# A change to a kernel

A Trainium2 kernel in raw Bass. Each change is traced through the code before it is run; then its result is given, and at the end why.

## The inputs

From the reference program:

~~~python
D_MODEL = 2048
BATCH = 1
SEQ = 512
DEPTH = 1
DEC_BATCH = 1
DEC_SEQ = 32
PAST_LEN = 512
CHUNK = 64
CONV_DIM = D_MODEL // 2
CONV_WIDTH = 31
GLA_HEADS = 4
GLA_DK = D_MODEL // 16
GLA_DV = D_MODEL // 8
GLA_RANK = 16
GLA_TAU = 16.0
QK_DIM = GLA_HEADS * GLA_DK
V_DIM = GLA_HEADS * GLA_DV
IN_COLS = 2 * CONV_DIM + 2 * QK_DIM + 2 * V_DIM + GLA_RANK
PEER_HEADS = 8
PEER_NKEYS = 128
PEER_TOPK = 16
PEER_DKEY = 256
PEER_BLOCK = 128
N_EXPERTS = PEER_NKEYS * PEER_NKEYS
LN_EPS = 1e-5
ALPHA = (2.0 * DEPTH) ** 0.25
BETA = (8.0 * DEPTH) ** -0.25
kernel_name = 'hymba_conformer_gla_peer_stream'
_drawn_inputs = setup_inputs
def setup_inputs(seed: int = 0) -> dict:
    key = jax.random.key(seed)
    ks = jax.random.split(key, 24)
    nrm = lambda i, shape, s: jax.random.normal(ks[i], shape, jnp.float32) * s
    dsc = D_MODEL ** -0.5
    w_in = jnp.concatenate([
        nrm(0, (DEPTH, D_MODEL, CONV_DIM), dsc * BETA),
        nrm(1, (DEPTH, D_MODEL, CONV_DIM), dsc),
        nrm(2, (DEPTH, D_MODEL, 2 * QK_DIM), dsc),
        nrm(3, (DEPTH, D_MODEL, V_DIM), dsc * BETA),
        nrm(4, (DEPTH, D_MODEL, V_DIM + GLA_RANK), dsc),
    ], axis=-1)
    return {
        'x_prompt': nrm(5, (BATCH, SEQ, D_MODEL), 1.0),
        'x_sample': nrm(6, (DEC_BATCH, DEC_SEQ, D_MODEL), 1.0),
        'state_conv': nrm(7, (DEPTH, DEC_BATCH, CONV_WIDTH - 1, CONV_DIM), 0.5),
        'state_gla': nrm(8, (DEPTH, DEC_BATCH, GLA_HEADS, GLA_DK, GLA_DV), 0.5),
        'w_in': w_in,
        'conv_w': nrm(9, (DEPTH, CONV_WIDTH, CONV_DIM), CONV_WIDTH ** -0.5),
        'conv_b': nrm(10, (DEPTH, CONV_DIM), 0.02),
        'conv_ln_g': 1.0 + nrm(11, (DEPTH, CONV_DIM), 0.02),
        'conv_ln_b': nrm(12, (DEPTH, CONV_DIM), 0.02),
        'gla_gate_w': nrm(13, (DEPTH, GLA_RANK, QK_DIM), GLA_RANK ** -0.5),
        'gla_gate_b': 1.0 + nrm(14, (DEPTH, QK_DIM), 0.1),
        'gla_norm_g': 1.0 + nrm(15, (DEPTH, V_DIM), 0.02),
        'w_out': nrm(16, (DEPTH, D_MODEL, D_MODEL), dsc * BETA),
        'ln1_g': 1.0 + nrm(17, (DEPTH, D_MODEL), 0.02),
        'ln1_b': nrm(18, (DEPTH, D_MODEL), 0.02),
        'peer_w_query': nrm(19, (DEPTH, D_MODEL, PEER_HEADS * PEER_DKEY), dsc),
        'peer_sub_keys': nrm(20, (DEPTH, PEER_HEADS, 2, PEER_NKEYS, PEER_DKEY // 2), (PEER_DKEY // 2) ** -0.5),
        'peer_u': nrm(21, (DEPTH, N_EXPERTS, D_MODEL), dsc),
        'peer_v': nrm(22, (DEPTH, N_EXPERTS, D_MODEL), BETA),
        'ln2_g': 1.0 + nrm(23, (DEPTH, D_MODEL), 0.02),
        'ln2_b': jax.random.normal(jax.random.fold_in(key, 99), (DEPTH, D_MODEL), jnp.float32) * 0.02,
    }
def setup_inputs(seed=0):
    import zlib
    import numpy as np
    out = dict(_drawn_inputs(seed))
    spreads = {}
    factors = {'conv_ln_g': 3.089,
     'conv_ln_b': 3.152,
     'gla_norm_g': 3.164,
     'ln2_g': 2.882,
     'ln2_b': 2.846}
    for name, (base, spread) in spreads.items():
        noise = np.random.default_rng([zlib.crc32(name.encode()), seed]).standard_normal(out[name].shape)
        drawn = base * np.exp(spread * noise) if base else spread * noise
        out[name] = __import__('jax').numpy.asarray(drawn.astype(out[name].dtype))
    for name, factor in factors.items():
        out[name] = (out[name] * factor).astype(out[name].dtype)
    return out
~~~

## The kernel

This version passes the check below. Parts that the changes do not touch are left out, as marked.

~~~python
from contextlib import ExitStack
import numpy as np
import concourse.bass as bass
from concourse import mybir
from concourse.alu_op_type import AluOpType as ALU
F32 = mybir.dt.float32
F32R = mybir.dt.float32r
BF16 = mybir.dt.bfloat16
U32 = mybir.dt.uint32
I32 = mybir.dt.int32
ACT = mybir.ActivationFunctionType
AX = mybir.AxisListType.X
P = 128
TP, TS = 512, 32
T = TP + TS
# ... lines 16 to 18 left out
KT = D // P
# ... lines 20 to 22 left out
EXT = NPAD + TP + NPAD + TS
YL = EXT - NPAD
HEADS, DK, DV, RANK = 4, 128, 256, 16
TAU = 16.0
CH = 64
NC = TP // CH
PH, NKEY, TOPK = 8, 128, 16
TT = 5
# ... lines 31 to 48 stand in the diff
NP = (NKEY - KU) // 2
HK = KT // 2
def n_op(kind, i):
    if kind == 4:
        return 7 * i + 8 if i + 1 < NP else 7 * i + 6
    if i == 0:
        return (1, 2, 5, 6, 3, 7).index(kind)
# ... lines 56 to 64 left out
assert NOPS == 7 * NP and 2 * KU % 16 == 0 and NP % 2 == 0
# ... lines 66 to 77 left out
    def done(self, ins, sem):
        self.inc(ins, sem)
        self.eng.wait_ge(sem, self.value(sem))
# ... lines 81 to 87 left out
class _Loop:
# ... lines 89 to 93 left out
        self.before = dict(self.c.base)
        self.c.loops.append((reg, self.per))
        return reg
    def __exit__(self, *e):
        self.c.loops.pop()
        if e[0] is None:
            for name in set(self.c.base) | set(self.per):
                got = self.c.base.get(name, 0) - self.before.get(name, 0)
                assert got == self.per.get(name, 0), (name, got, self.per.get(name, 0))
                self.c.base[name] = self.before.get(name, 0) + self.n * got
        return self.fori.__exit__(*e)
def program(nc, xT, w_in, w_f, w_out, w_q, u_t, v_t, conv_state, conv_w, conv_vec, gla_state,
            gate_w, gate_b, norm_g, ln_vec, sub_keys, ident_in, iota_in, masks_in,
            y_out, conv_p, conv_s, gla_p, gla_s, g_dram, h_dram, yf_dram, hf_dram):
    ctx = ExitStack()
    with ctx:
        lo0 = -(-nc.sbuf_base // 32) * 32
        def at(name, shape, dt, off):
            return nc.alloc_sbuf_tensor_at(name, shape, dt, offset=lo0 + off)
        def sem(name):
            return ctx.enter_context(nc.semaphore(name))
        ROW = T * 4
        X0, X1 = 0, KT * ROW
        M0, M1 = 2 * KT * ROW, 3 * KT * ROW
        R0 = 4 * KT * ROW
        TILE = KT * P * 4
        C0 = R0 + 6 * TILE
        S0 = C0 + 2656
        xh = at("xh", [P, KT, T], F32R, X0)
        xl = at("xl", [P, KT, T], F32R, X1)
        r1 = at("r1", [P, KT, T], F32, X0)
        mh = at("mh", [P, KT, T], F32R, M0)
        ml = at("ml", [P, KT, T], F32R, M1)
        x_raw = at("x_raw", [P, KT, T], F32, M0)
# ... lines 128 to 130 left out
        ident = at("ident", [P, P], F32, C0)
# ... lines 132 to 138 left out
        z = at("z", [P, 6, T], F32, M0)
        bcum = at("bcum", [P, T], F32, M0 + 6 * ROW)
        keep = at("keep", [P, T], F32, M0 + 7 * ROW)
# ... lines 142 to 144 left out
        qe = [at(f"qe{u}", [P, T], F32, M0 + (14 + u) * ROW) for u in range(2)]
        ke = [at(f"ke{u}", [P, T], F32, M1 + (14 + u) * ROW) for u in range(2)]
        masks = at("masks", [CH, 7, CH], F32, S0)
        gw = at("gw", [RANK, HEADS, P], F32, S0 + 1792)
        flr = at("flr", [RANK, T], F32, S0 + 3840)
        vN = at("vN", [CH, NC + 1, DV], F32, S0 + 6016)
        scT = at("scT", [CH, NC + 1, CH], F32, S0 + 15232)
        dist1 = at("dist1", [P, T], F32, S0 + 17536)
        s_new = at("s_new", [P, DV], F32, S0 + 19712)
        cwt = at("cwt", [P, CT, CW], F32, S0 + 20768)
        dist = [dist0, dist1]
        stmp = at("stmp", [CH, NC + 1, CH], F32, M1 + 9216)
        hf = at("hf", [P, CT, T], F32, M1 + CT * ROW)
        E0 = M0 + CT * ROW
        ext = at("ext", [P, 2, EXT], F32, E0)
        csum1 = at("csum1", [P, T], F32, E0 + 2 * EXT * 4)
        csum2 = at("csum2", [P, T], F32, E0 + 2 * EXT * 4 + ROW)
        E1 = E0 + 2 * EXT * 4 + 2 * ROW
        cst = at("cst", [P, CT, NPAD], F32, E1)
        cpo = at("cpo", [P, 2, CT, NPAD], F32, E1 + CT * NPAD * 4)
        assert E1 + 3 * CT * NPAD * 4 <= M0 + 14 * ROW
        F0 = M1 + CT * ROW
# ... lines 167 to 170 left out
        sum1 = at("sum1", [P, T], F32, S0 + 9344)
        sum2 = at("sum2", [P, T], F32, S0 + 11520)
        sq = at("sq", [P, T], F32, S0 + 13696)
        tmp = [at(f"tmp{u}", [P, T], F32, S0 + 15872 + u * ROW) for u in range(2)]
        NX = 8
        x2t = [at(f"x2t{u}", [P, T], F32, S0 + u * ROW) for u in range(NX)]
        SC = 4
        qT = at("qT", [P, 2, T], F32, M0)
        skT = at("skT", [P, 2 * PH, P], F32, M0 + 2 * ROW)
        o = M1
        sc = at("sc", [P, SC, TT, P], F32, o); o += SC * TT * P * 4
# ... lines 182 to 186 left out
        si = at("si", [P, 2, TT, 16], U32, o); o += 640
        sif = at("sif", [P, 2, TT, 16], F32, o); o += 640
        bs = at("bs", [P, TT, 16], F32, o); o += 320
        pos = at("pos", [P, TT, 16], U32, o); o += 320
        pab = at("pab", [P, 2, TT, 16], U32, o); o += 640
        pabf = at("pabf", [P, 2, TT, 16], F32, o); o += 640
        assert o <= M1 + KT * ROW, o - M1
        picks = at("picks", [P, 3, TT, PH, 16], F32, S0)
        gsum = at("gsum", [P, TT * PH], F32, S0 + 7680)
# ... lines 196 to 221 stand in the diff
        assert M0 + 4 * ROW <= HG and HG + EG * ROWD <= M0 + 4 * ROW + 2 * HK * TH * 4
        y_sp = at("y_sp", [P, D], F32, HG + EG * ROWD)
        assert HG + EG * ROWD + D * 4 <= M1
        acc = at("acc", [P, KT, T], F32, M1)
        gt = at("gt", [P, EG, TD], F32, S0)
        hg = at("hg", [P, EG, TD], F32, HG)
        wt = at("wt", [P, 2, TD], F32, S0 + EG * ROWD)
        assert (EG + 2) * ROWD <= 15520
        fsum1 = at("fsum1", [P, T], F32, M0)
        fsum2 = at("fsum2", [P, T], F32, M0 + ROW)
        fsq = [at(f"fsq{u}", [P, T], F32, M0 + (2 + u) * ROW) for u in range(2)]
        XT = HK * TH * 4
        t1h, t1l, t2h = [at(n, [P, HK, TH], F32R, M0 + 4 * ROW + j * XT) for j, n in enumerate(("t1h", "t1l", "t2h"))]
        t2l, t4h, t4l = [at(n, [P, HK, TH], F32R, M1 + j * XT) for j, n in enumerate(("t2l", "t4h", "t4l"))]
        xt_raw = at("xt_raw", [P, HK, TH], F32, M1 + 3 * XT)
        wraw2 = at("wraw2", [P, KT, P], F32, M1 + 3 * XT)
        assert 4 * ROW + 3 * XT == KT * ROW and 4 * XT == KT * ROW
        ps = ctx.enter_context(nc.psum_tensor("ps", [P, 8, 512], F32))
        x_in = [sem(f"x_in{i}") for i in range(4)]
        consts_in, wf_in, keys_in = sem("consts_in"), sem("wf_in"), sem("sub_keys_in")
        w_in_s = [sem("w_slot0_in"), sem("w_slot1_in")]
# ... lines 243 to 246 left out
        dve, act = sem("dve_step"), sem("act_step")
# ... lines 248 to 269 left out
        q_out, s_mm, s_out, topk_s, gd_s, ge_s, picks_s = (
            sem("q_out"), sem("key_scores"), sem("key_scores_out"), sem("head_picked"), sem("gate_diff"),
            sem("gate_exp"), sem("picks_ready"))
        zero_set, g_zero, g_ids, g_put, pk_s = (
# ... lines 274 to 284 left out
        wp_s, wh_s = sem("w_pair_product"), sem("w_pair_hi")
        wp0_s, wh0_s, w0_s = sem("w_first_product"), sem("w_first_hi"), sem("w_first_ready")
        q_spread, rms_used = sem("deviation_spread"), sem("rms_used")
        n2_sq, n2_used, n2_st, n2_mm, n2_dve, n2_pool, n2_out, y_st = (
            sem("norm2_square"), sem("norm2_square_used"), sem("norm2_sums"), sem("norm2_mean_mm"),
            sem("norm2_by_dve"), sem("norm2_by_pool"), sem("norm2_out"), sem("y_stored"))
        POOL_K = range(2, KT, 3)
# ... lines 292 to 302 stand in the diff
        x2_dram = nc.dram_tensor("x2_scratch", (P, KT, T), F32, kind="Internal").ap()
        h_flat = h_dram.rearrange("n p u t -> (n p u t)")
        h_slots = h_flat[0:NKEY * P * SD]
        h_slot = h_slots.rearrange("(n u p t) -> n p u t", u=2, p=P, t=SD)
        h_elem = h_slots.rearrange("(a o) -> a o", o=1)
        h_dense = h_flat[NKEY * P * SD:].rearrange("(g p n u t) -> g n p u t", g=NG, p=P, u=2, t=TD)
        h_group = h_flat[NKEY * P * SD:].rearrange("(g p q) -> g p q", g=NG, p=P)
# ... lines 310 to 312 left out
        assert BLK * HEADS == A_OUT and 2 * HEADS == CT
        A_V = A_U + KU
        D0 = A_V
        halves = [slice(h * TH, (h + 1) * TH) for h in range(2)]
# ... lines 317 to 322 left out
        chunks = [(c, c * CH, CH) for c in range(NC)] + [(NC, TP, TS)]
# ... lines 324 to 330 left out
        def quarter(q):
            return slice(q * TQ, (q + 1) * TQ)
        def yd(u, d):
            return ps[:, 4 + 2 * u + d, 0:TD]
        KEEP = {0: 0, 1: 1, 2: 3}
        TURN = 2
        def f(ap):
            return ap.bitcast(F32)
        def raw(t, half):
            w = (wraw[:, 1], wraw[:, 0], wraw2[:])[t % 3]
            return w[:, half * HK:(half + 1) * HK]
        def op_part(w, q):
            return w[:, q // 2, (q % 2) * HK:(q % 2 + 1) * HK]
        def x_part(a, c, h):
            return a[:, c * HK:(c + 1) * HK, halves[h]]
# ... lines 346 to 356 left out
        def _(sp):
            def load(dst, src, s):
                sp.dma_start(dst, src).then_inc(s, 16)
            def tile(src, u):
                load(wraw[:, u], src, w_in_s[u])
# ... lines 362 to 369 left out
            for dst, src in ((ident, ident_in), (iota, iota_in), (cvec, conv_vec), (gb, gate_b), (ng, norm_g),
                             (lvec, ln_vec), (masks, masks_in), (gw, gate_w), (cwt, conv_w)):
                load(dst[:], src, consts_in)
            def stream(src, n0, i0, i1):
                s = pairs(src)
                with sp.Fori(0, i1 - i0) as i:
                    for u in range(2):
                        sp.wait_ge(wlo, i * 2 + (n0 + u - 1))
                        tile(s[bass.ds(i + i0, 1), u].rearrange("o p k c -> (o p) k c"), u)
            i_last = BLK * LAST // 2
            stream(w_in, 2, 1, i_last + 1)
            for i, p in enumerate((i_last + 2, i_last + 3, i_last + 1, i_last + 4)):
# ... lines 382 to 401 left out
            def v_rows_in(g, m):
                for d in range(2):
                    to = v_dst[g, m, d] if isinstance(g, int) else v_dst[bass.ds(g, 1), m, d].rearrange("o j e c -> (o j) e c")
                    fr = v_src[g, m, d] if isinstance(g, int) else v_src[bass.ds(g, 1), m, d].rearrange("o j e c -> (o j) e c")
# ... lines 406 to 423 left out
            def g_pair(g, q):
                a = g_rows[g] if isinstance(g, int) else g_rows[bass.ds(g, 1)].rearrange("o j e t -> (o j) e t")
                load(gt[:, 2 * q:2 * q + 2], a[:, 2 * q:2 * q + 2], g_in[q])
            def h_pair(g, q):
                a = h_dense[g, q] if isinstance(g, int) else h_dense[bass.ds(g, 1), q].rearrange("o p u t -> (o p) u t")
                load(hg[:, 2 * q:2 * q + 2], a, h_in[q])
            def v_tile_in(g, m):
                sp.wait_ge(dlo, g * EG + (A_V + m - 1 - D0))
                tile(vs[g, m] if isinstance(g, int) else vs[bass.ds(g, 1), m].rearrange("o p k c -> (o p) k c"), m % 2)
# ... lines 433 to 444 left out
            def acc_load(j):
                load(acc[:, 4 * j:4 * j + 4], x2_dram[:, 4 * j:4 * j + 4], acc_in[j])
# ... lines 447 to 455 left out
            for m in range(2, EG):
                v_tile_in(0, m)
                if m == 2:
                    for v in range(2):
                        sp.wait_ge(h_st[v], 32 * (NKEY // 4))
# ... lines 461 to 478 left out
            with sp.Fori(1, NG - 2) as g:
                v_group_in(g)
            v_group_in(NG - 2, True)
            for m in range(EG):
                v_tile_in(NG - 1, m)
            for k in range(0, KT, 2):
                sp.wait_ge(n2_out, k + 2)
                sp.dma_start(y_out[:, k:k + 2], acc[:, k:k + 2]).then_inc(y_st, 16)
            sp.wait_ge(y_st, 16 * (KT // 2))
        @block.gpsimd
        def _(pool):
            nc.gpsimd.memset(ones[:], 1.0).then_inc(ones_set, 1)
            def lo(n, u, freed):
# ... lines 492 to 494 left out
                for k in range(0, KT, 4):
                    part = slice(k, k + 4)
# ... lines 497 to 516 left out
            def column(a, x, s):
                return a[:, s:s + 1] if s < SLOTS else x[:, s - SLOTS:s - SLOTS + 1]
            def v_gather(s):
                if s >= 3:
                    pool.wait_ge(slot_s, s - 2)
                nc.gpsimd.indirect_dma_start(
                    gath[s % 3][:], None, v_rows,
                    bass.IndirectOffsetOnAxis(ap=column(s_ids, x_ids, s), axis=0)).then_inc(sv_in[s % 3], 16)
# ... lines 525 to 537 stand in the diff
                nc.gpsimd.indirect_dma_start(
                    g_elem, bass.IndirectOffsetOnAxis(ap=idx, axis=0), gate, None,
                    compute_op=ALU.add).then_inc(g_put, 16)
            for h in range(PH):
                if h:
                    pool.wait_ge(g_put, 16 * PUTS * h)
# ... lines 544 to 550 stand in the diff
            for v in range(2):
                pool.wait_ge(h_st[v], 32 * (NKEY // 4))
            for s in range(HB):
                h_gather(s)
            for s in range(ALL):
                v_gather(s)
                if s + HB < ALL:
                    h_gather(s + HB)
            pool.wait_ge(root_s, HEADS + 4)
            for i, k in enumerate(POOL_K):
                nc.gpsimd.tensor_tensor(acc[:, k], acc[:, k], fsum1[:], ALU.subtract).then_inc(n2_pool, 1)
                pool.wait_ge(n2_pool, 2 * i + 1)
                nc.gpsimd.tensor_tensor(acc[:, k], acc[:, k], fsum2[:], ALU.mult).then_inc(n2_pool, 1)
        @block.tensor
        def _(pe):
            mat = nc.tensor.matmul
            def job(u, n, ah, al, out, waits, first_k=None, ks=range(KT), begin=True, end=True):
                def product(w, m, k):
                    for h in range(2):
                        ins = mat(out[:, h], w[:, u, k], m[:, k, halves[h]],
# ... lines 571 to 589 left out
            for k in range(KT):
                if k % 4 == 0:
                    pe.wait_ge(x_in[k // 4], 16)
                for h in range(2):
                    ins = mat(ps[0:RANK, 4 + h, 0:TH], wf_raw[:, k], x_raw[:, k, halves[h]],
                              start=(k == 0), stop=(k == KT - 1))
            ins.then_inc(f_mm, 1)
            def mean_mm(s1, s2, b, wait, value, done):
                pe.wait_ge(wait, value)
                for j, s in enumerate((s1, s2)):
                    for i in range(2):
                        ins = mat(ps[:, b + 2 * j + i, 0:TH], ones[:], s[:, halves[i]], start=True, stop=True)
                ins.then_inc(done, 1)
            def quarter_sums(s, bank, j, first=True, last=True):
                for q in range(4):
                    ins = mat(ps[32 * q:32 * q + 32, bank, j * TQ:(j + 1) * TQ], ones[:, 0:32], s[:, quarter(q)],
                              start=first, stop=last)
                return ins
            def norm_mm(s1, s2, bank, wait, value, done):
# ... lines 609 to 611 left out
                for i in range(2):
                    ins = mat(yr(0)[:, i], ones[:], s1[:, halves[i]], start=True, stop=True)
                ins.then_inc(done, 1)
            def spread(dev, n, to):
                pe.wait_ge(root_s, n)
                for q in range(4):
                    ins = mat(to[:, q // 2, q % 2 * TQ:(q % 2 + 1) * TQ],
                              ident[:, 32 * q:32 * q + 1].to_broadcast([P, P]), dev, start=True, stop=True)
# ... lines 620 to 659 left out
            def gla(h):
# ... lines 661 to 710 left out
                mat(ps[:, 4, 0:DV], kdN[0:TS, NC], vN[0:TS, NC], start=True, stop=True).then_inc(p_mm, 1)
# ... lines 712 to 784 left out
            def key_scores(u, n):
                pe.wait_ge(q_out, n + 1)
                if not (isinstance(n, int) and n < 2):
                    pe.wait_ge(s_out, n - 1)
                for tt, (t0, m) in enumerate(TOPK_TILES):
                    o_ps = ps[0:m, 4 + 2 * u, tt * P:tt * P + P] if tt < 4 else ps[0:m, 5 + 2 * u, 0:P]
                    key = skT[:, n] if isinstance(n, int) else skT[:, bass.ds(n, 1)].rearrange("p o c -> p (o c)")
                    ins = mat(o_ps, qT[:, u, t0:t0 + m], key, start=True, stop=True)
# ... lines 793 to 811 left out
            def product(kind, ready, waits, bh, bl, q):
# ... lines 813 to 816 left out
                for k in range(HK):
                    for w, m in ((ah, bh), (ah, bl), (al, bh)):
                        ins = mat(bank(kind), w[:, k], m[:, k], start=(k == 0 and w is ah and m is bh),
                                  stop=(k == HK - 1 and w is al))
                ins.then_inc(prod, 1)
            def pair(i, first=False):
                n = [n_op(kind, 0) + 1 if first else i * 7 + j for j, kind in enumerate((1, 2, 4, 5, 6, 3, 7))]
# ... lines 824 to 837 left out
            pe.wait_ge(s_out, NQ)
# ... lines 839 to 842 left out
            def v_products(v, u, d, e, out, begin, end):
                for w, m in ((wh, Wh[v]), (wh, Wl[v]), (wl, Wh[v])):
                    ins = mat(out, w[:, u, d * EG + e], m[:, e],
                              start=(begin and e == 0 and w is wh and m is Wh[v]),
                              stop=(end and e == EG - 1 and w is wl))
                return ins
            def v_out(i, u, d):
                k = 2 * u + d if isinstance(i, int) and i == 0 else None
                return (ps[:, KEEP[k], 0:TD], True) if k in KEEP else (yd(u, d), False)
            def v_tile(g, v, i, u):
                pe.wait_ge(dlo, (g * EG + (A_V + u + 1 - D0)) + i * 2)
                pe.wait_ge(w_s, g * (EG // 2) + EG // 2)
                for d in range(2):
                    pe.wait_ge(y_add, g * KT + (i * 4 + (2 * u + d + 1)))
                    out, kept = v_out(i, u, d)
                    for e in range(EG):
                        ins = v_products(v, u, d, e, out, not kept or (isinstance(g, int) and g == 0),
                                         not kept or (isinstance(g, int) and g == NG - 1))
                    ins.then_inc(mm, 1)
            def v_tiles(g, v, i0):
                with pe.Fori(i0, EG // 2) as i:
                    for u in range(2):
                        v_tile(g, v, i, u)
            def v_group(g, v):
                for u in range(2):
                    v_tile(g, v, 0, u)
                v_tiles(g, v, 1)
# ... lines 870 to 878 left out
            v_tile(0, 0, 0, 1)
            v_tiles(0, 0, 1)
            v_group(1, 1)
            with pe.Fori(1, NG // 2 - 1) as g:
                for v in range(2):
                    v_group(g * 2 + v, v)
            pe.wait_ge(blk_sum, 7 * NP)
            for m in range(EG):
                v_tile(NG - 2, 0, m // 2, m % 2)
                if m < 4:
                    if m == 0:
                        pe.wait_ge(y_sp_s, 1)
                    else:
                        pe.wait_ge(y_sp_u, m)
                    for j in range(4):
# ... lines 894 to 907 stand in the diff
        @block.scalar
        def _(a):
            C = Counts(a)
            go = nc.scalar.activation
            def hi(n, u, freed):
                a.wait_ge(w_in_s[u], n * 8 + (16 - 8 * u))
                if freed is not None:
                    a.wait_ge(mm, freed)
                go(wh[:, u], wraw[:, u], ACT.Copy).then_inc(whi, 1)
            a.sem_inc(h_out, 2)
            for i in range(4):
                a.wait_ge(x_in[i], 16)
                go(xh[:, 4 * i:4 * i + 4], x_raw[:, 4 * i:4 * i + 4], ACT.Copy).then_inc(x_hi, 1)
# ... lines 921 to 923 left out
            go(parts(flr[:]), ps[0:RANK, 4:6, 0:TH], ACT.Copy).then_inc(f_out, 1)
# ... lines 925 to 958 left out
            def evict(h, j, rounds=True):
# ... lines 960 to 965 left out
                go(parts(z[:, j]), zr(j % 2), ACT.Silu if j >= 4 else ACT.Copy,
# ... lines 967 to 973 left out
            def gla(h):
# ... lines 975 to 1007 left out
                go(vN[:, 0:NC].rearrange("p (b c) v -> p b (c v)", c=2), ps[0:CH, 4:8, :], ACT.Copy).then_inc(vt_out, 1)
                a.wait_ge(vt_mm, 2 * h + 2)
                go(vN[0:TS, NC], ps[0:TS, 4, 0:DV], ACT.Copy).then_inc(vt_out, 1)
                a.wait_ge(kt_mm, h + 1)
                go(kdN[:, 0:NC].rearrange("p (b c) v -> p b (c v)", c=4), ps[0:CH, 4:6, :], ACT.Copy)
                go(kdN[0:TS, NC], ps[0:TS, 6, 0:P], ACT.Copy).then_inc(kt_out, 1)
# ... lines 1014 to 1027 left out
                for v in range(2):
                    go(z[:, 2 + v, 0:TP], ps[:, 4 + v, :], ACT.Copy)
                    go(ke[v][:, 0:TP], ps[:, 4 + v, :], ACT.Square)
                go(z[:, 2:4, TP:T], ps[:, 6, 0:2 * TS].rearrange("p (v t) -> p v t", v=2), ACT.Copy)
                for v in range(2):
                    ins = go(ke[v][:, TP:T], ps[:, 6, v * TS:(v + 1) * TS], ACT.Square)
                ins.then_inc(o_out, 1)
                if not nxt:
# ... lines 1036 to 1041 left out
                    for i in range(2):
                        r = slice(i * CT // 2, (i + 1) * CT // 2)
# ... lines 1044 to 1058 left out
            for i in range(0, CT, 2):
                if i == CT - 2:
                    a.wait_ge(head_out, HEADS)
                go(mh[:, CT + i:CT + i + 2], hf[:, i:i + 2], ACT.Copy).then_inc(mixh_s, 1)
            for c in range(CT + 1):
# ... lines 1064 to 1067 left out
                if c:
                    a.wait_ge(ysilu_s, c)
                    go(mh[:, c - 1], yf[:, c - 1], ACT.Copy).then_inc(mixh_s, 1)
            def mix_tile(i, t0, u):
# ... lines 1072 to 1075 left out
                go(sq[:], r1[:, bass.ds(i * 2 + (t0 + u), 1)].rearrange("p o t -> p (o t)"),
                   ACT.Square).then_inc(rsq_s, 1)
            with C.loop(NO // 4, {}) as i:
                for u in range(2):
                    mix_tile(i, 0, u)
                    a.wait_ge(zero_set, 1)
                    for j in range(2):
                        g = g_rows[bass.ds(i * 4 + (2 * u + j), 1)].rearrange("o j e t -> (o j) e t")
# ... lines 1084 to 1093 left out
            def x2_round(k):
                a.wait_ge(x2a_s, k + 1)
                go(xh[:, k], x2t[k % NX][:], ACT.Copy).then_inc(x2h_s, 1)
# ... lines 1097 to 1104 left out
            def q_evict(u, n, hi_next):
                a.wait_ge(mm, n + (A_Q + 1))
                if not (isinstance(n, int) and n < 2):
                    a.wait_ge(s_mm, n - 1)
                go(parts(qT[:, u]), zr(u), ACT.Copy).then_inc(q_out, 1)
                if hi_next:
                    hi(n + (A_Q + 2), u, None)
            def score_evict(n, slot, first=False):
                a.wait_ge(s_mm, n + 1)
# ... lines 1114 to 1120 stand in the diff
                    score_evict(n - 1, n - 1, True)
            with a.Fori(1, NQ // SC - 1) as i:
                for j in range(SC):
                    q_evict(j % 2, i * SC + j, True)
                    score_evict(i * SC + (j - 1), (j - 1) % SC)
            for n in range(NQ - SC, NQ):
                q_evict(n % 2, n, True)
# ... lines 1128 to 1134 left out
            def h_store(p):
                g, n, b = p // 4, p % 4, p % 2
                a.dma_start(h_dense[g, n], hb[:, b, :, 0:TD]).then_inc(h_st[b], 16)
                a.dma_start(h_slot[p], hb[:, b, :, TD:T]).then_inc(h_st[b], 16)
            def x_sum_hi(to, n):
                a.wait_ge(xt_s, n)
                go(to, xt_raw[:], ACT.Copy).then_inc(xt_hi, 1)
            def op_round(kind, i):
# ... lines 1143 to 1152 left out
                go(op_part(wh, q), op_src(kind, i), ACT.Copy).then_inc(op_hi, 1)
# ... lines 1154 to 1158 left out
            for n in range(KU):
# ... lines 1160 to 1172 left out
                if n == 13:
                    a.wait_ge(gd_s, 1)
                    go(picks[:, 0], picks[:, 0], ACT.Exp).then_inc(ge_s, 1)
# ... lines 1176 to 1181 left out
            for i in range(NP):
# ... lines 1183 to 1185 left out
                go(hblk(i, 0, 0), bank(1), ACT.Copy).then_inc(part_s, 1)
# ... lines 1187 to 1198 left out
            for e in range(EG):
                a.wait_ge(wp0_s, e + 1)
                go(Wh[0][:, e], wt[:, e % 2], ACT.Copy).then_inc(wh0_s, 1)
# ... lines 1202 to 1205 left out
            def w_round(g, v, q):
                a.wait_ge(wp_s, g * (EG // 2) + (EG // 2 + q + 1))
                go(Wh[v][:, 2 * q:2 * q + 2], wt[:], ACT.Copy).then_inc(wh_s, 1)
# ... lines 1209 to 1213 left out
            with a.Fori(0, (NG - 2) // 2) as i:
                for v in range(2):
                    v_rounds(i * 2 + v, 1 - v)
            v_rounds(NG - 2, 1)
            for m in range(EG):
                n = (NG - 1) * EG + m
                if m + 2 < EG:
                    hi(A_V + n + 2, m % 2, A_V + 2 * n + 2)
                for k in (2 * m, 2 * m + 1):
                    a.wait_ge(y_add, AHEAD + (NG - 1) * KT + k + 1)
                    if k >= 2:
                        a.wait_ge(n2_used, k - 1)
                    go(fsq[k % 2][:], acc[:, k], ACT.Square).then_inc(n2_sq, 1)
# ... lines 1227 to 1230 left out
            go(parts(fsum2[:]), zr(0), ACT.Copy).then_inc(root_s, 1)
# ... lines 1232 to 1241 left out
            a.wait_ge(g_zero, 16 * 2 * NG)
            for v in range(2):
                a.wait_ge(h_st[v], 32 * (NKEY // 4))
        @block.vector
        def _(v_):
            C = Counts(v_)
            tt_, ts_, stt_, cp = (nc.vector.tensor_tensor, nc.vector.tensor_scalar,
# ... lines 1249 to 1251 left out
            v_.sem_inc(y_add, AHEAD)
            C.base[y_add.name] = AHEAD
            v_.sem_inc(rsq_u, 1)
# ... lines 1255 to 1270 left out
            def gla(h):
# ... lines 1272 to 1290 left out
                def take_scores(l):
# ... lines 1292 to 1294 left out
                    src = ps[0:CH, b, :].rearrange("p (c t) -> p c t", c=NC)
# ... lines 1296 to 1299 left out
                    dst = scT if l == 1 else stmp
# ... lines 1301 to 1353 left out
                if h == HEADS - 1:
# ... lines 1355 to 1357 left out
                    v_.sem_inc(cst_s, 1)
# ... lines 1359 to 1379 left out
                for v in range(2):
                    j = 2 * h + v
                    to = hf[:, j] if h == HEADS - 1 else z[:, 2 + v]
# ... lines 1383 to 1464 left out
            with C.loop(NO // 2, {dve: 4, r_s: 2, rsq_u: 2}) as i:
                for u in range(2):
                    n = bass.ds(i * 2 + u, 1)
                    v_.wait_ge(mm, i * 2 + (A_OUT + u + 1))
                    C.done(stt_(parts(one(r1[:, n])), parts(one(f(xh[:, n]))), ALPHA, zr(u), ALU.mult, ALU.add), dve)
                    C.done(stt_(one(r1[:, n]), one(f(xl[:, n])), ALPHA, one(r1[:, n]), ALU.mult, ALU.add), r_s)
# ... lines 1471 to 1473 left out
            v_.sem_inc(rst_s, 1)
            v_.wait_ge(rmean_mm, 1)
            norm_stats(D, tmp[0], tmp[1], rmean_mm, 3)
            v_.wait_ge(g_zero, 16 * 2 * NG)
            for ks in [(0,)] + [(k, k + 1) for k in range(1, KT - 1, 2)] + [(KT - 1,)]:
                for k in ks:
# ... lines 1480 to 1482 left out
                    C.inc(stt_(parts(x2t[k % NX][:]), yr(0), -1.0 / D, parts(r1[:, k]), ALU.mult, ALU.add), dve)
# ... lines 1484 to 1486 left out
            C.done(nc.vector.memset(sc[:], 0.0), sc_set)
            LOWEST = -3.0e38
            def top16(vals, work, best, num, used):
                for tt in range(TT):
                    ins = nc.vector.max(best[:, tt, 0:8], vals[:, tt])
                C.done(ins, dve)
                for tt in range(TT):
                    nc.vector.max_index(num[:, tt, 0:8], best[:, tt, 0:8], vals[:, tt])
                    ins = nc.vector.match_replace(work[:, tt], best[:, tt, 0:8], vals[:, tt], LOWEST)
                C.done(ins, used)
                for tt in range(TT):
                    ins = nc.vector.max(best[:, tt, 8:16], work[:, tt])
                C.done(ins, dve)
                for tt in range(TT):
                    ins = nc.vector.max_index(num[:, tt, 8:16], best[:, tt, 8:16], work[:, tt])
# ... lines 1502 to 1504 left out
            for h in range(PH):
                for p in range(2):
                    v_.wait_ge(s_out, 2 * h + p + 1)
                    top16(sc[:, (2 * h + p) % SC], scw, sv[:, p], si[:, p], topk_s)
# ... lines 1509 to 1513 left out
                cp(picks[:, 0, :, h], bs[:])
                ts_(pab[:, 0], pos[:], 4, None, ALU.logical_shift_right)
                C.done(ts_(pab[:, 1], pos[:], 15, None, ALU.bitwise_and), dve)
# ... lines 1517 to 1519 left out
                for p in range(2):
# ... lines 1521 to 1523 left out
                    C.done(nc.vector.tensor_reduce(picks[:, 1 + p, :, h], oh[:], AX, ALU.add), dve)
            g2 = picks[:, 0].rearrange("p t h k -> p (t h) k")
# ... lines 1526 to 1529 left out
            def x_sum(first, then, n):
                C.done(tt_(xt_raw[:], *first, ALU.subtract), dve)
                for j, (b, op) in enumerate(then):
# ... lines 1533 to 1536 left out
            def x_sum_lo(to, hi, n):
                v_.wait_ge(xt_hi, n)
                C.done(tt_(to, xt_raw[:], f(hi), ALU.subtract), xt_lo)
# ... lines 1540 to 1549 left out
            C.done(nc.vector.tensor_reduce(gsum[:], g2, AX, ALU.add), dve)
            C.done(nc.vector.reciprocal(gsum[:], gsum[:]), dve)
            C.done(tt_(g2, g2, gs_b, ALU.mult), picks_s)
            def sparse(a):
                return picks[:, a, SPARSE].rearrange("p h k -> p (h k)")
            C.done(tt_(s_h[:], ident[:], iota[:], ALU.mult), dve)
            C.done(nc.vector.tensor_reduce(s_tok[:], s_h[:], AX, ALU.add), dve)
            cp(s_gate[:], sparse(0))
# ... lines 1558 to 1575 stand in the diff
            C.done(ts_(g_idx[:], g_idx[:], EG - 1, None, ALU.bitwise_and), dve)
            C.done(cp(g_col[0][:], g_idx[:]), dve)
            C.done(ts_(g_col[0][:], g_col[0][:], float(TD - P * TD), None, ALU.mult), dve)
            C.done(stt_(g_col[1][:], flat(1), float(P * TD), g_col[0][:], ALU.mult, ALU.add), dve)
            C.done(stt_(g_col[0][:], flat(2), float(EG * TD), g_col[1][:], ALU.mult, ALU.add), dve)
            for tt in G_TILES:
                ins = ts_(g_col[1][:, tt], g_col[0][:, tt], s_tok[:], float(TOPK_TILES[tt][0]), ALU.add, ALU.add)
            C.done(ins, dve)
            for tt in G_TILES:
                ins = cp(g_idx[:, tt], g_col[1][:, tt])
# ... lines 1586 to 1602 left out
            def block(kind, i, to, src):
# ... lines 1604 to 1606 left out
                C.done(tt_(hblk(i, *to), hblk(i, *src), bank(kind), ALU.add), blk_sum)
# ... lines 1608 to 1641 left out
            def w_products(g, q):
                e = slice(2 * q, 2 * q + 2)
# ... lines 1644 to 1647 left out
            def w_lows(g, v, q):
                e = slice(2 * q, 2 * q + 2)
                v_.wait_ge(wh_s, g * (EG // 2) + q + 1)
                C.inc(tt_(Wl[v][:, e], wt[:], f(Wh[v][:, e]), ALU.subtract), w_s)
            def add_pair(n):
# ... lines 1653 to 1658 left out
                a_, src = acc[:, 2 * m:2 * m + 2, 0:TD], ps[:, 4 + 2 * (n % 2):6 + 2 * (n % 2), 0:TD]
                if n < EG:
                    for k in (2 * m, 2 * m + 1):
                        v_.wait_ge(acc_in[k // 4], 16)
                    C.done(stt_(a_, a_, ALPHA, src, ALU.mult, ALU.add), y_add)
                else:
                    C.done(tt_(a_, a_, src, ALU.add), y_add)
                v_.sem_inc(y_add, 1)
                C.base[y_add.name] += 1
            def add_y(n, d):
                if n < (NG - 1) * EG and 2 * (n % EG) + d in KEEP:
                    v_.sem_inc(y_add, 1)
# ... lines 1671 to 1674 left out
                a_ = acc[:, k, 0:TD]
                if k in KEEP:
                    C.done(stt_(a_, a_, ALPHA, ps[:, KEEP[k], 0:TD], ALU.mult, ALU.add), y_add)
                elif n < EG:
                    v_.wait_ge(acc_in[k // 4], 16)
                    C.done(stt_(a_, a_, ALPHA, yd(n % 2, d), ALU.mult, ALU.add), y_add)
                else:
                    C.done(tt_(a_, a_, yd(n % 2, d), ALU.add), y_add)
            def v_lo_split(n):
                v_.wait_ge(whi, A_V + n + 1)
                v_.wait_ge(mm, A_V + 2 * n - 2)
# ... lines 1686 to 1697 stand in the diff
                    C.inc(ts_(y[:], gath[s % 3][:], w, None, ALU.mult), slot_s)
                else:
                    v_.wait_ge(slot_s, s)
                    C.inc(stt_(y[:], gath[s % 3][:], w, y[:], ALU.mult, ALU.add), slot_s)
            def w_lo(e):
                v_.wait_ge(wh0_s, e + 1)
                C.inc(tt_(Wl[0][:, e], wt[:, e % 2], f(Wh[0][:, e]), ALU.subtract), w0_s)
# ... lines 1705 to 1712 left out
                    v_lo_first(0)
                if e:
                    w_lo(e - 1)
            w_lo(EG - 1)
            v_.wait_ge(w0_s, EG)
            for s in (wp_s, wh_s, w_s):
                v_.sem_inc(s, EG // 2)
# ... lines 1720 to 1731 stand in the diff
                    v_.wait_ge(slot_s, SLOTS)
                    v_.sem_inc(y_sp_s, 1)
                if n > (NG - 2) * EG and m <= 4:
                    v_.wait_ge(y_turn, m)
# ... lines 1736 to 1744 stand in the diff
                    w_products(g + 1, m - 3)
                add_pair(n)
                todo = list(slots_at(n))
                for s in todo[:1]:
                    slot(s)
                if m == 6:
                    w_lows(g + 1, (g + 1) % 2, 3)
# ... lines 1752 to 1763 stand in the diff
                C.done(tt_(fsum1[:], fsum1[:], acc[:, k], ALU.add), dve)
                v_.wait_ge(n2_sq, k + 1)
                C.done(tt_(fsum2[:], fsum2[:], fsq[k % 2][:], ALU.add), n2_used)
            v_.sem_inc(n2_st, 1)
            v_.wait_ge(n2_mm, 1)
            norm_stats(D, fsq[0], fsq[1], n2_mm, 4)
            for k in range(KT):
                if k not in POOL_K:
                    a_ = parts(acc[:, k])
                    C.done(stt_(a_, yr(0), -1.0 / D, a_, ALU.mult, ALU.add), dve)
                    C.inc(tt_(a_, a_, yr(1), ALU.mult), n2_dve)
# ... lines 1775 to 1783 left out
def kernel(x_prompt, x_sample, state_conv, state_gla, w_in, conv_w, conv_b, conv_ln_g, conv_ln_b,
# ... lines 1785 to 1791 left out
    part = {n: _tiles(w_in[:, o[i]:o[i + 1]], P) for i, n in enumerate(["val", "gate", "q", "k", "v", "g"])}
# ... lines 1793 to 1800 left out
    pv = np.asarray(peer_v)[0].reshape(NG, EG, P, EG, 2, P).transpose(0, 3, 2, 4, 1, 5)
    ins = {
# ... lines 1803 to 1807 left out
        "u_t": np.ascontiguousarray(np.asarray(peer_u)[0].reshape(NKEY, P, KT, P).transpose(0, 3, 2, 1)),
        "v_t": np.ascontiguousarray(pv).reshape(NG * EG, P, KT, P),
# ... lines 1810 to 1817 left out
        "sub_keys": np.ascontiguousarray(
            np.asarray(peer_sub_keys)[0].reshape(2 * PH, NKEY, P).transpose(2, 0, 1)),
        "ident": np.eye(P, dtype=np.float32),
# ... lines 1821 to 1828 left out
    args.append(nc.dram_tensor("g_scratch", (NGC, P, P, GC), F32, kind="Internal").ap())
    args.append(nc.dram_tensor("h_scratch", (NKEY // 2, P, 2, T), F32, kind="Internal").ap())
# ... lines 1831 to 1841 left out
~~~

## The check

Each version is built for the chip and then run in the instruction-level simulator with its race detector on. The run must end, and the outputs must be finite and agree with the reference within bounds. A version can fail by a data race, a semaphore race, a deadlock, NaN or inf, wrong values, a read of memory that it has not written, or a refusal by the build. The simulator fills memory that was never written with NaN and refuses most reads of bytes that still belong to an earlier tile. The race detector takes semaphore waits and drains, with what follows from them, as order. Queue order serves between TensorE's matmuls and transposes, except in the row-tile case below; on another engine it does not order a compute instruction's write after an earlier compute instruction's read, whatever the distance. It also counts as data races, when nothing orders them, two engines on one PSUM bank and 32-partition quadrant, reads included; two matmuls from different row tiles of one tiling mode into one bank and quadrant; and two Pool instructions in which different Q7 cores both read or both write the same 16 partitions, the cores being counted from each operand's start partition. A wait on an engine's compute instruction covers its earlier compute instructions. Most reads of SBUF or PSUM bytes last written under another tensor's name are refused, padding included.

## Change 1, to the kernel above

~~~diff
--- before.py
+++ after.py
@@ -31,18 +31,18 @@
 EG = 8
 NG = NKEY // EG
 GC = 32
-TD = 384
+RT, NB = 64, 2
+TD = T - P - RT
 SD = T - TD
-NGC = TD // GC
+NGC = -(-TD // GC)
 SLOTS = PH * TOPK
-NB = P // TS
-XSLOTS = SLOTS // NB
+XSLOTS = -(-SLOTS // NB)
 ALL = SLOTS + XSLOTS
-HB = 32
+HB = 8
 EPS = 1e-5
 ALPHA = 2.0 ** 0.25
 AHEAD = 4
-TOPK_TILES = ((0, P), (P, P), (2 * P, P), (T - P, P), (TD, TS))
+TOPK_TILES = ((0, P), (P, P), (2 * P, P), (T - P, P), (TD, RT))
 SPARSE, REST = 3, 4
 LEVELS = (32, 16, 8, 4, 2, 1)
 KU = 16
@@ -196,26 +196,27 @@
         ROWD = TD * 4
         g_col = [at(f"g_col{i}", [P, TT, P], dt, S0 + 7840 + i * TT * P * 4) for i, dt in enumerate((F32, F32, U32))]
         g_idx = g_col.pop()
-        x_ids = at("x_ids", [P, XSLOTS], U32, S0 + 15520)
-        x_hid = at("x_hid", [P, XSLOTS], U32, S0 + 15648)
-        x_gate = at("x_gate", [P, XSLOTS], F32, S0 + 15776)
-        r_ids = at("r_ids", [TS, SLOTS], U32, S0 + 15904)
-        r_hid = at("r_hid", [TS, SLOTS], U32, S0 + 16416)
-        x_h = at("x_h", [P, XSLOTS], F32, S0 + 16928)
-        x_w = at("x_w", [P, XSLOTS], F32, S0 + 17056)
-        r_f = at("r_f", [TS, SLOTS], F32, S0 + 17184)
-        fold = at("fold", [P, TS], F32, S0 + 17696)
+        XB = XSLOTS * 4
+        x_ids, x_hid = [at(n, [P, XSLOTS], U32, S0 + 15520 + k * XB) for k, n in enumerate(("x_ids", "x_hid"))]
+        x_gate, x_h, x_w = [at(n, [P, XSLOTS], F32, S0 + 15520 + (2 + k) * XB) for k, n in enumerate(("x_gate", "x_h", "x_w"))]
+        fold = at("fold", [P, RT], F32, S0 + 15520 + 5 * XB)
+        o = 15520 + 5 * XB + RT * 4
+        r_ids, r_hid = [at(n, [RT, SLOTS], U32, S0 + o + k * SLOTS * 4) for k, n in enumerate(("r_ids", "r_hid"))]
+        r_f = at("r_f", [RT, SLOTS], F32, S0 + o + 2 * SLOTS * 4)
+        o += 3 * SLOTS * 4
+        assert o + 5 * SLOTS * 4 + 4 <= 21760
         zeros = at("zeros", [P, 4, TD], F32, S0)
-        s_ids = at("s_ids", [P, SLOTS], U32, S0 + 17824)
-        s_hid = at("s_hid", [P, SLOTS], U32, S0 + 18336)
-        s_gate = at("s_gate", [P, SLOTS], F32, S0 + 18848)
-        s_h = at("s_h", [P, SLOTS], F32, S0 + 19360)
-        s_w = at("s_w", [P, SLOTS], F32, S0 + 19872)
-        s_tok = at("s_tok", [P, 1], F32, S0 + 20384)
+        s_ids = at("s_ids", [P, SLOTS], U32, S0 + o + 0 * SLOTS * 4)
+        s_hid = at("s_hid", [P, SLOTS], U32, S0 + o + 1 * SLOTS * 4)
+        s_gate = at("s_gate", [P, SLOTS], F32, S0 + o + 2 * SLOTS * 4)
+        s_h = at("s_h", [P, SLOTS], F32, S0 + o + 3 * SLOTS * 4)
+        s_w = at("s_w", [P, SLOTS], F32, S0 + o + 4 * SLOTS * 4)
+        s_tok = at("s_tok", [P, 1], F32, S0 + o + 5 * SLOTS * 4)
         hb = at("hb", [P, 2, 2, T], F32, M0)
-        Wh = [at(f"Wh{v}", [P, EG, TD], F32R, X0 + v * 2 * EG * ROWD) for v in range(2)]
-        Wl = [at(f"Wl{v}", [P, EG, TD], F32R, X0 + v * 2 * EG * ROWD + EG * ROWD) for v in range(2)]
-        G0 = X0 + 4 * EG * ROWD
+        WROW = 384 * 4
+        Wh = [at(f"Wh{v}", [P, EG, 384], F32R, X0 + v * 2 * EG * WROW)[:, :, 0:TD] for v in range(2)]
+        Wl = [at(f"Wl{v}", [P, EG, 384], F32R, X0 + (v * 2 + 1) * EG * WROW)[:, :, 0:TD] for v in range(2)]
+        G0 = X0 + 4 * EG * WROW
         gath = [at(f"gath{v}", [P, D], F32, G0 + v * D * 4) for v in range(3)]
         y_x = at("y_x", [P, D], F32, G0 + 3 * D * 4)
         HG = G0 + 4 * D * 4
@@ -292,11 +293,12 @@
         ids_s, rows_in, dlo, slot_s, y_sp_s, y_turn, y_sp_u = (
             sem("slot_ids"), sem("v_rows_laid"), sem("w_lo_split_dve"), sem("slot_added"),
             sem("slots_done"), sem("slots_turned"), sem("turned_used"))
-        sh_in = [sem(f"slot_h_in{b}") for b in range(ALL // HB)]
+        sh_in = [sem(f"slot_h_in{b}") for b in range(2)]
+        assert ALL % HB == 0 and SLOTS % HB == 0
         sv_in = [sem(f"slot_v_in{b}") for b in range(3)]
         G_TILES = range(SPARSE)
         PUTS = len(G_TILES) * TOPK
-        g_flat = g_dram.rearrange("c j i t -> (c j i t)")
+        g_flat = g_dram.rearrange("c j i t -> (c j i t)")[0:NKEY * P * TD]
         g_elem = g_flat.rearrange("(a o) -> a o", o=1)
         g_rows = g_flat.rearrange("(g j e t) -> g j e t", j=P, e=EG, t=TD)
         v_rows = nc.dram_tensor("v_rows", (NKEY * P, D), F32, kind="Internal").ap()
@@ -525,13 +527,13 @@
             def h_gather(s):
                 nc.gpsimd.indirect_dma_start(
                     column(s_h, x_h, s), None, h_elem,
-                    bass.IndirectOffsetOnAxis(ap=column(s_hid, x_hid, s), axis=0)).then_inc(sh_in[s // HB], 16)
+                    bass.IndirectOffsetOnAxis(ap=column(s_hid, x_hid, s), axis=0)).then_inc(sh_in[s // HB % 2], 16)
             pool.wait_ge(g_ids, 1)
-            r_gate = picks[0:TS, 0, REST].rearrange("p h k -> p (h k)")
+            r_gate = picks[0:RT, 0, REST].rearrange("p h k -> p (h k)")
             for b in range(NB):
-                to, fr = slice(b * TS, (b + 1) * TS), slice(b * XSLOTS, (b + 1) * XSLOTS)
+                to, fr = slice(b * RT, (b + 1) * RT), slice(b * XSLOTS, min(SLOTS, (b + 1) * XSLOTS))
                 for dst, src in ((x_ids, r_ids), (x_hid, r_hid), (x_gate, r_gate)):
-                    nc.gpsimd.dma_start(dst[to], src[:, fr]).then_inc(pk_s, 16)
+                    nc.gpsimd.dma_start(dst[to, 0:fr.stop - fr.start], src[:, fr]).then_inc(pk_s, 16)
             pool.wait_ge(g_zero, 16 * 2 * NG)
             pool.wait_ge(pk_s, 16 * 3 * NB)
             def put(idx, gate):
@@ -544,7 +546,8 @@
                 for k in range(TOPK):
                     c = h * TOPK + k
                     for tt in G_TILES:
-                        put(g_idx[:, tt, c:c + 1], picks[:, 0, tt, h, k:k + 1])
+                        m = min(P, TD - TOPK_TILES[tt][0])
+                        put(g_idx[0:m, tt, c:c + 1], picks[0:m, 0, tt, h, k:k + 1])
             pool.wait_ge(ids_s, 1)
             pool.wait_ge(rows_in, 16 * 2 * NKEY)
             pool.wait_ge(prod, NOPS)
@@ -894,14 +897,17 @@
                         k = 4 * m + j
                         ins = nc.tensor.transpose(ps[:, TURN, j * P:(j + 1) * P], y_sp[:, k * P:(k + 1) * P], ident[:])
                     ins.then_inc(y_turn, 1)
-                if m == EG - 2:
-                    pe.wait_ge(y_sp_u, 4)
+            for m in range(EG):
+                v_tile(NG - 1, 1, m // 2, m % 2)
+                if m in (0, 2):
+                    half = m // 2
+                    pe.wait_ge(y_sp_u, 4 + half)
                     pe.wait_ge(y_sp_s, 2)
-                    for k in range(KT):
-                        ins = mat(ps[:, TURN, k * TS:(k + 1) * TS], y_x[:, k * P:(k + 1) * P], fold[:],
+                    for j in range(HK):
+                        k = half * HK + j
+                        ins = mat(ps[:, TURN, j * RT:(j + 1) * RT], y_x[:, k * P:(k + 1) * P], fold[:],
                                   start=True, stop=True)
                     ins.then_inc(y_turn, 1)
-            v_group(NG - 1, 1)
             norm_mm(fsum1, fsum2, QB, n2_st, 1, n2_mm)
             spread(fsq[1][:, 0:TQ], HEADS + 3, yr(1))
             spread(fsq[1][:, 0:TQ], HEADS + 3, zr(0))
@@ -1114,7 +1120,7 @@
                 if not first:
                     a.wait_ge(topk_s, n - (SC - 1))
                 go(sc[:, slot, 0:4].rearrange("p q k -> p (q k)"), ps[:, 4 + 2 * (slot % 2), :], ACT.Copy)
-                go(sc[0:TS, slot, 4], ps[0:TS, 5 + 2 * (slot % 2), 0:P], ACT.Copy).then_inc(s_out, 1)
+                go(sc[0:RT, slot, 4], ps[0:RT, 5 + 2 * (slot % 2), 0:P], ACT.Copy).then_inc(s_out, 1)
             for n in range(SC):
                 q_evict(n % 2, n, True)
                 if n:
@@ -1558,18 +1564,17 @@
             C.done(stt_(s_w[:], sparse(1), float(P), sparse(2), ALU.mult, ALU.add), dve)
             cp(s_ids[:], s_w[:])
             C.done(ts_(s_h[:], s_w[:], float(SD), s_tok[:], ALU.mult, ALU.add), dve)
-            C.done(ts_(s_h[:], s_h[:], float(TS), None, ALU.add), dve)
+            C.done(ts_(s_h[:], s_h[:], float(RT), None, ALU.add), dve)
             C.done(cp(s_hid[:], s_h[:]), dve)
             def rest(a):
-                return picks[0:TS, a, REST].rearrange("p h k -> p (h k)")
+                return picks[0:RT, a, REST].rearrange("p h k -> p (h k)")
             C.done(stt_(r_f[:], rest(1), float(P), rest(2), ALU.mult, ALU.add), dve)
             cp(r_ids[:], r_f[:])
-            C.done(ts_(r_f[:], r_f[:], float(SD), s_tok[0:TS], ALU.mult, ALU.add), dve)
+            C.done(ts_(r_f[:], r_f[:], float(SD), s_tok[0:RT], ALU.mult, ALU.add), dve)
             C.done(cp(r_hid[:], r_f[:]), dve)
-            C.done(tt_(fold[:], ident[:, 0:TS], ident[:, TS:2 * TS], ALU.add), dve)
-            for b in range(2, NB):
-                ins = tt_(fold[:], fold[:], ident[:, b * TS:(b + 1) * TS], ALU.add)
-                C.done(ins, ids_s if b == NB - 1 else dve)
+            for x in (x_ids, x_hid, x_gate):
+                C.done(nc.vector.memset(x[:], 0), dve)
+            C.done(tt_(fold[:], ident[:, 0:RT], ident[:, RT:2 * RT], ALU.add), ids_s)
             def flat(a):
                 return picks[:, a].rearrange("p t h k -> p t (h k)")
             C.done(cp(g_idx[:], flat(1)), dve)
@@ -1686,12 +1691,13 @@
                 C.inc(tt_(wl[:, n % 2], wraw[:, n % 2], f(wh[:, n % 2]), ALU.subtract), dlo)
             def slot(s):
                 if s % HB == 0:
-                    v_.wait_ge(sh_in[s // HB], 16 * HB)
+                    v_.wait_ge(sh_in[s // HB % 2], 16 * HB * (s // HB // 2 + 1))
                     if s < SLOTS:
                         b = slice(s, s + HB)
                         C.done(tt_(s_w[:, b], s_h[:, b], s_gate[:, b], ALU.mult), dve)
                     else:
-                        C.done(tt_(x_w[:], x_h[:], x_gate[:], ALU.mult), dve)
+                        b = slice(s - SLOTS, s - SLOTS + HB)
+                        C.done(tt_(x_w[:, b], x_h[:, b], x_gate[:, b], ALU.mult), dve)
                 v_.wait_ge(sv_in[s % 3], 16 * (s // 3 + 1))
                 y, w = (y_sp, s_w[:, s:s + 1]) if s < SLOTS else (y_x, x_w[:, s - SLOTS:s - SLOTS + 1])
                 if s in (0, SLOTS):
@@ -1720,12 +1726,12 @@
                 C.base[s.name] = EG // 2
             block(4, NP - 1, (1, 0), (1, 0))
             v_lo_first(1)
-            STEP0, STEPS = EG, (NG - 1) * EG - EG - 2
+            STEP0, STEPS = 3, (NG - 1) * EG - 4
             def slots_at(n):
                 i = n - STEP0
                 return range(i * ALL // STEPS, (i + 1) * ALL // STEPS) if 0 <= i < STEPS else ()
-            assert SLOTS in slots_at((NG - 3) * EG) or SLOTS < slots_at((NG - 3) * EG)[0]
-            assert ALL - 1 in slots_at((NG - 2) * EG + EG - 3)
+            assert SLOTS < slots_at((NG - 2) * EG)[0]
+            assert ALL - 1 in slots_at((NG - 1) * EG - 2)
             for n in range((NG - 1) * EG):
                 g, m = n // EG, n % EG
                 if n == (NG - 2) * EG:
@@ -1736,9 +1742,6 @@
                     a_ = acc[:, 4 * m - 4:4 * m, T - P:T]
                     C.inc(stt_(a_, a_, ALPHA, ps[:, TURN].rearrange("p (k t) -> p k t", k=4), ALU.mult, ALU.add),
                           y_sp_u)
-                if n == (NG - 2) * EG + EG - 2:
-                    v_.wait_ge(slot_s, ALL)
-                    v_.sem_inc(y_sp_s, 1)
                 if 4 <= m < 7:
                     w_lows(g + 1, (g + 1) % 2, m - 4)
                 if 3 <= m < 7:
@@ -1752,12 +1755,16 @@
                 v_lo_split(n + 2)
                 for s in todo[1:]:
                     slot(s)
-            v_.wait_ge(y_turn, 5)
-            a_ = acc[:, :, TD:T - P]
-            C.done(stt_(a_, a_, ALPHA, ps[:, TURN].rearrange("p (k t) -> p k t", k=KT), ALU.mult, ALU.add), dve)
+            v_.wait_ge(slot_s, ALL)
+            v_.sem_inc(y_sp_s, 1)
             nc.vector.memset(fsum1[:], 0.0)
             C.done(nc.vector.memset(fsum2[:], 0.0), dve)
             for k in range(KT):
+                if k % HK == 0:
+                    v_.wait_ge(y_turn, 5 + k // HK)
+                    a_ = acc[:, k:k + HK, TD:T - P]
+                    C.done(stt_(a_, a_, ALPHA, ps[:, TURN, 0:HK * RT].rearrange("p (k t) -> p k t", k=HK),
+                                ALU.mult, ALU.add), y_sp_u)
                 add_y((NG - 1) * EG + k // 2, k % 2)
                 if k % 2 and k < KT - 4:
                     v_lo_split((NG - 1) * EG + k // 2 + 2)
~~~

### Trace

1. The diff, hunk by hunk.
 - Constants: RT=64, NB=2, TD=544-128-64=352, SD=192, NGC=11, XSLOTS=64, ALL=192, HB=8; `TOPK_TILES` ends in (352, 64).
 - SBUF: the x_, r_, s_ tensors and `fold` are re-laid from S0+15520. `Wh`/`Wl` keep 384-wide rows and are cut to TD. G0 uses WROW.
 - `sh_in` becomes two semaphores, and `g_flat` is cut to NKEY*P*TD.
 - Pool: `h_gather` alternates semaphores, the x_ DMAs use RT, and `put` is limited to m partitions.
 - PE: the fold matmuls move from group NG-2 into group NG-1, in two halves, into bank TURN=2.
 - ACT: the last score tile has 64 rows.
 - DVE ids: RT offsets, three memsets and a two-term `fold`.
 - DVE `slot`: alternating waits, and `x_w` per batch.
 - DVE steps: STEP0=3, STEPS=116, with the `y_sp_s` increment removed from the loop.
 - DVE tail: the `y_sp_s` increment, the fsum memsets, then the two halves of the fold add inside the k loop.

2. Shapes and indices. The g scratch holds 11·128·128·32 elements, which equals 16384·352, so `g_flat` is exactly whole. The h scratch splits into 192 and 352 of 544. A slot index is expert·192 + 64 + token for the last 128 tokens, and expert·192 + token for the 64 rest tokens. The largest is below 3.15 million, exact in fp32. Tile 2 covers tokens 256 to 383, but `m = min(P, TD - TOPK_TILES[tt][0])` gives 96, so tokens 352 to 383 are put only through the rest path. This closes.

3. Space at S0. 15520 + 5·256 = 16800; `fold` ends at 17056; the r_ tensors end at 18592; the s_ tensors end at 21152, and `s_tok` at 21156, under 21760. `gt` takes 11264 bytes and `wt` ends at 14080, under 15520. The new memsets of x_ids, x_hid and x_gate precede the g_idx work on DVE, and Pool's DMAs follow `pool.wait_ge(g_ids, 1)`. The line that increments g_ids is left out.

4. Can an increment of `sh_in` meet the wrong wait? Batch b uses semaphore b%2, and DVE waits for 128·(b//2+1). The first gather of batch b+2 is `h_gather(8b+16)`, issued after `v_gather(8b+8)`, which waits for slot_s ≥ 8b+6. Slot 8b+5 comes after the DVE wait for batch b at slot 8b, so the later batch cannot help that wait. For progress, the last gather of batch b follows `v_gather(8b-1)`, which needs slot_s ≥ 8b-3; DVE has finished slot 8b-1 by then. No race and no cycle here.

5. Step counts. At n=3, i=0 gives slot 0. At n=112, i=109 starts at 20928//116=180, above 128. At n=118, i=115 gives slots 190 and 191. Both asserts hold. Slot 0 at n=3 needs `rows_in`, whose issuing loop is left out; nothing printed shows a cycle.

6. TURN and the counters. The transposes give y_turn 1 to 4, and DVE reads give y_sp_u 1 to 4. In the last group, PE after tile 0 waits for y_sp_u ≥ 4 and y_sp_s ≥ 2, then writes 8·64 = 512 columns, one bank. DVE waits for y_turn 5, reads and raises y_sp_u to 5. PE after tile 2 waits for 5 and writes the second half; DVE waits for 6 at k=8. Tile 2 needs y_add ≥ 246, that is k=0 and 1 added with AHEAD=4, and DVE does those before k=8. There is no deadlock and the bank is ordered.

7. Is y_x still intact when PE reads it in the last group? Addresses from X0=0:
 - ROW = 544·4 = 2176, and M0 = 2·16·2176 = 69632.
 - G0 = 4·8·1536 = 49152, so y_x lies at 49152 + 3·8192 = 73728 to 81920.
 - fsum1 is 69632 to 71808.
 - fsum2 is 71808 to 73984.
 - fsq[0] is 73984 to 76160, and fsq[1] is 76160 to 78336.

 So fsum2 shares 256 bytes with y_x, columns 0 to 63. The fsq tensors cover y_x bytes 256 to 4608, which reach into column block k=8.

8. Order around those bytes. The old tail had `v_.wait_ge(y_turn, 5)` before the memsets, so every fold matmul had finished reading y_x. The new tail is `v_.sem_inc(y_sp_s, 1)`, then `nc.vector.memset(fsum1[:], 0.0)` and `C.done(nc.vector.memset(fsum2[:], 0.0), dve)`. Only afterwards, at k=0, comes `v_.wait_ge(y_turn, 5 + k // HK)`.

 PE waits for `y_sp_s` 2, which is raised before the memset, and then reads `y_x[:, k * P:(k + 1) * P]` with k=0, columns 0 to 127. No wait puts that read before the memset, nor the memset before that read. The Trainium skill's architecture page says engines run in parallel and meet only through semaphores, with unsynchronised access to the same memory a hazard.

 Could the PSUM counters order it by accident? PE's y_sp_u ≥ 4 comes from the reads at n=116, earlier than the memset. Its y_add waits for tile 0 are met by adds before the tail. Neither orders the pair, so the race stands on every schedule.

9. The second half is also exposed. ACT's `go(fsq[k % 2][:], acc[:, k], ACT.Square)` for k=1 waits only for y_add ≥ 4+240+2. The half-1 matmul for k=8 reads y_x bytes 4096 to 4608, inside fsq[1], after tile 2. No printed wait orders that square after the read either. On the data side, if the memset lands first, block 0 folds zeros, and the bytes carry another tensor's name.

10. Other tail accesses. `acc[:, k:k + HK, TD:T - P]` is disjoint from the 0:TD adds, and `C.done(..., y_sp_u)` precedes the add that releases ACT's square. This closes.

11. Forecast: allocation, counts and indices hold. The first fault met is DVE's memset of fsum2 against PE's read of y_x over bytes 73728 to 73984, with nothing ordering them. A stale-name refusal at the same read is a possible other report if the memset lands first, but the unordered pair exists on every schedule. The fsq write ranks after it. A data race is expected.

Verdict before the run: it fails with a data race (chance of passing: 4 in 100).

### Result

The version failed with a data race.

~~~text
RaceCondition: Single-core race (core 0)
READ(y_x_152) without proper synchronization with prior op WRITE(fsum2_159) which is DVE instruction #3086, but this READ is only synchronized with DVE instructions through #3083.
Prior Instruction I-21846 : DVE Memset out=[dt.float32@fsum2_159_set:[[544, 128], [1, 544]]] mode=Const constant=0  update:S[dve_step]++1
Current Instruction I-11820 :  PE Matmult wait:S[slots_done]>=2 out=[dt.float32@ps_set+1024:[[4096, 128], [1, 64]]] in=[dt.float32@fold_133_set:[[64, 128], [1, 64]], dt.float32@y_x_152_set:[[2048, 128], [1, 128]]] start_tensor_calc=True stop_tensor_calc=True tile_size=(128, 128) tile_position=(0, 0) 
~~~

## Trying a fix

Step 8 found it: READ(y_x_152) is PE's first fold matmul, waiting only for `slots_done` 2, and WRITE(fsum2_159) is DVE's memset #3086, beyond the #3083 synchronized. Moving the four norm tensors to the finished gather buffers also cures step 9's fsq overlap.

~~~diff
--- before.py
+++ after.py
@@ -229,7 +229,8 @@
         wt = at("wt", [P, 2, TD], F32, S0 + EG * ROWD)
         assert (EG + 2) * ROWD <= 15520
-        fsum1 = at("fsum1", [P, T], F32, M0)
-        fsum2 = at("fsum2", [P, T], F32, M0 + ROW)
-        fsq = [at(f"fsq{u}", [P, T], F32, M0 + (2 + u) * ROW) for u in range(2)]
+        assert 4 * ROW <= 3 * D * 4
+        fsum1 = at("fsum1", [P, T], F32, G0)
+        fsum2 = at("fsum2", [P, T], F32, G0 + ROW)
+        fsq = [at(f"fsq{u}", [P, T], F32, G0 + (2 + u) * ROW) for u in range(2)]
         XT = HK * TH * 4
         t1h, t1l, t2h = [at(n, [P, HK, TH], F32R, M0 + 4 * ROW + j * XT) for j, n in enumerate(("t1h", "t1l", "t2h"))]
~~~

The four tensors take 49152 to 57856, above `Wl` and below y_x at 73728. They cover `gath` bytes whose last reads DVE has waited for through `slot_s` at ALL; ACT's squares follow through `y_add`. No count changes. The remaining risks are a left-out access to those bytes and a second fault in the last group, where PSUM bank TURN and the later counts have not yet run. Both seem small, so a pass is likely. Chance of passing: 85 in 100.

The patched version passed the check.

The pass bears out step 8's race. Step 9's `fsq` overlap, removed by the same lines, was not tested alone; the patched version was not run on a chip. The patch cures the fault by separating the bytes and gives up no overlap in time and no part of the change. The first try's "waiting only for `slots_done` 2" is too narrow: `pe.wait_ge(y_sp_u, 4 + half)` precedes that matmul as well.

## Why change 1 failed

A wait protects every later write of its own engine to the bytes it covers, not just the statement beneath it. Before the change `v_.wait_ge(y_turn, 5)` stood ahead of both memsets, so the reads of `y_x` were over; the change moved it into the k loop.

A chip would be exposed too: the Trainium skill's architecture page calls unsynchronised access to the same memory a real hazard, and a memset landing first would zero columns 0 to 63 on the way into the fold.

The trace in hindsight. The forecast was right, and step 8 decided it. Step 7's addresses hold when recounted. Step 9 says that block 0 would fold zeros; the memset of `fsum2` reaches only columns 0 to 63 of its 128.

The `fsq` overlap of step 9 was not reported, since the run stopped at the first race. In the patched version `fsq` ends at G0 + 8704, below `y_x` at G0 + 24576, so that overlap is gone.

Steps 3 and 5 rested on left-out lines for `g_ids` and `rows_in`; the patched version, with those parts unchanged, passed in the simulator.

To carry over. When a change moves a wait later in an engine's program, check each access that used to stand behind it, by byte offset, against what another engine may still be reading or writing, including buffers with other names at the same addresses. In SBUF, where the bytes meet and one side writes, a wait must order the pair, or the bytes must be separated.
